# A change to a kernel

A Trainium2 kernel in Tile for eight cores. Each change is traced through the code before it is run; then its result is given, and at the end why.

## The inputs

From the reference program:

~~~python
D_MODEL = 1024
BATCH = 1
SEQ = 256
DEPTH = 2
GRID_W = 64
CTX_LEN = 256
HEAD_DIM = 64
D_MIX = D_MODEL
CONV_CH = D_MIX // 4
NA_HEADS = (3 * D_MIX // 8) // HEAD_DIM
NA_DIM = NA_HEADS * HEAD_DIM
SW_HEADS = (D_MIX - CONV_CH - NA_DIM) // HEAD_DIM
SW_KV_HEADS = 2
SW_DIM = SW_HEADS * HEAD_DIM
SW_KV_DIM = SW_KV_HEADS * HEAD_DIM
CONV_WIDTH = 3
NA_WIN_R = 8
NA_WIN_C = 16
NA_QB = 16
NA_KB = NA_QB + NA_WIN_C
SW_RADIUS = 128
SW_BLOCK = 128
ROPE_THETA = 10000.0
D_FF = 2816
N_EXPERTS = 8
TOP_K = 2
D_FF_EXPERT = 3584
N_DENSE = (DEPTH + 1) // 2
N_MOE = DEPTH // 2
EPS = 1e-6
NEG_INF = -1e30
Q_SPLITS = [CONV_CH, 2 * CONV_CH, 3 * CONV_CH, 3 * CONV_CH + NA_DIM]
KV_OFF = 3 * CONV_CH + NA_DIM + SW_DIM
KV_SPLITS = [NA_DIM, 2 * NA_DIM, 2 * NA_DIM + SW_KV_DIM]
KV_WIDTH = 2 * NA_DIM + 2 * SW_KV_DIM
D_IN = KV_OFF + KV_WIDTH
kernel_name = "hybrid_ctxprefix_conv_natten_swa_moe"
_drawn_inputs = setup_float32
def setup_float32(seed: int = 0) -> dict:
    key = jax.random.key(0)
    ks = iter(jax.random.split(key, 24))
    def nrm(shape, scale):
        return jax.random.normal(next(ks), shape, jnp.float32) * scale
    return {
        'x': nrm((BATCH, SEQ, D_MODEL), 1.0),
        'c': nrm((BATCH, D_MODEL), 1.0),
        'ctx': nrm((BATCH, CTX_LEN, D_MODEL), 1.0),
        'c_ctx': nrm((D_MODEL,), 1.0),
        'w_ada': nrm((DEPTH, D_MODEL, 6 * D_MODEL), 0.5 * D_MODEL ** -0.5),
        'b_ada': nrm((DEPTH, 6 * D_MODEL), 0.02),
        'g_norm1': 1.0 + nrm((DEPTH, D_MODEL), 0.02),
        'g_norm2': 1.0 + nrm((DEPTH, D_MODEL), 0.02),
        'w_in': nrm((DEPTH, D_MODEL, D_IN), D_MODEL ** -0.5),
        'conv_w': nrm((DEPTH, CONV_WIDTH, CONV_CH), CONV_WIDTH ** -0.5),
        'na_rpb': nrm((DEPTH, NA_HEADS, 2 * NA_WIN_R - 1, 2 * NA_WIN_C - 1), 0.1),
        'sw_sink': nrm((DEPTH, SW_HEADS), 0.5),
        'g_mix': 1.0 + nrm((DEPTH, D_MIX), 0.02),
        'w_out': nrm((DEPTH, D_MIX, D_MODEL), D_MIX ** -0.5),
        'ffn_w_gate': nrm((N_DENSE, D_MODEL, D_FF), D_MODEL ** -0.5),
        'ffn_w_up': nrm((N_DENSE, D_MODEL, D_FF), D_MODEL ** -0.5),
        'ffn_w_down': nrm((N_DENSE, D_FF, D_MODEL), D_FF ** -0.5),
        'w_router': nrm((N_MOE, D_MODEL, N_EXPERTS), D_MODEL ** -0.5),
        'moe_w_gate': nrm((N_MOE, N_EXPERTS, D_MODEL, D_FF_EXPERT), D_MODEL ** -0.5),
        'moe_w_up': nrm((N_MOE, N_EXPERTS, D_MODEL, D_FF_EXPERT), D_MODEL ** -0.5),
        'moe_w_down': nrm((N_MOE, N_EXPERTS, D_FF_EXPERT, D_MODEL), D_FF_EXPERT ** -0.5),
        'g_final': 1.0 + nrm((D_MODEL,), 0.02),
    }
def setup_float32(seed=0):
    import zlib
    import numpy as np
    out = dict(_drawn_inputs(seed))
    spreads = {}
    factors = {'g_norm1': 3.727,
     'g_norm2': 3.225,
     'na_rpb': 8.0,
     'sw_sink': 8.0,
     'g_mix': 4.162,
     'g_final': 2.737}
    for name, (base, spread) in spreads.items():
        noise = np.random.default_rng([zlib.crc32(name.encode()), seed]).standard_normal(out[name].shape)
        drawn = base * np.exp(spread * noise) if base else spread * noise
        out[name] = __import__('jax').numpy.asarray(drawn.astype(out[name].dtype))
    for name, factor in factors.items():
        out[name] = (out[name] * factor).astype(out[name].dtype)
    return out
def setup_inputs():
    return {k: jnp.asarray(v).astype(jnp.bfloat16) for k, v in setup_float32(0).items()}
~~~

## The kernel

This version passes the check below. Parts that the changes do not touch are left out, as marked.

~~~python
import numpy as np
import ml_dtypes
import concourse.bass as bass
from concourse import mybir
from contextlib import ExitStack
BF = mybir.dt.bfloat16
F16 = mybir.dt.float16
F32 = mybir.dt.float32
I16 = mybir.dt.int16
I32 = mybir.dt.int32
U32 = mybir.dt.uint32
ALU = mybir.AluOpType
# ... lines 13 to 31 left out
def _masks():
    q = np.arange(256)
    cq, ck = (q % 64)[:, None], (q % 64)[None, :]
    cs = np.clip(cq - 8, 0, 48)
# ... lines 36 to 43 left out
def _tables():
    t = np.arange(256)
    inv = (10000.0 ** (-np.arange(16, dtype=np.float32) / 16)).astype(np.float32)
    row = (t // 64).astype(np.float32)[:, None] * inv
# ... lines 48 to 59 left out
def _packed():
    rev = np.zeros((128, 128), np.float32)
    rot = np.zeros((128, 128), np.float32)
    for qq in range(128):
        i, c = qq // 64, qq % 64
        rev[64 * (1 - i) + 63 - c, qq] = 1.0
        if qq % 32 < 16:
            rot[qq + 16, qq] = -1.0
# ... lines 68 to 73 stand in the diff
    out = outs[0]
# ... lines 75 to 80 stand in the diff
        NW = 11
        pp = es.enter_context(tc.psum_pool(name="psum", bufs=1))
        ET = mybir.EngineType
# ... lines 84 to 92 left out
        def big(shape, dt, name):
            return wk.tile(shape, dt, name=name, tag="ring", bufs=NW)
        la = wk.tile([128, 10240], I16, name="la", tag="la", bufs=1)
        la_at = [0]
        def la_tile(cols, dt):
            n = cols * mybir.dt.size(dt) // 2
            v = la[:, la_at[0]:la_at[0] + n]
            la_at[0] += n
            assert la_at[0] <= 10240
            return v if dt == I16 else v.bitcast(dt)
        chunks = []
        DEPTH_DMA = 4
        def bulk(dst, src):
            ins_ = Q.dma_start(out=dst, in_=src)
            if len(chunks) >= DEPTH_DMA:
                tc.add_manual_dep(ins_.ins, chunks[-DEPTH_DMA].ins.name, mybir.DependencyInfo(mybir.DependencyClass.Sync, mybir.DependencyReason.DATA), reason="a short DMA queue in front of the exchanges")
            chunks.append(ins_)
        ccb = cp.tile([128, 2], BF, name="ccb")
        wada = {}
        xt = {}
        Q.dma_start(out=ccb[:, 0:1], in_=ins["c"].rearrange("o p -> p o"))
        S.dma_start(out=ccb[:, 1:2], in_=ins["c_ctx"][:].unsqueeze(1))
        S.preload_act_table_set("natural_log_exp_and_others")
        wada[0, 0] = big([128, 2048], BF, "wada00")
        Q.dma_start(out=wada[0, 0][:], in_=ins["w_ada"][0, :, 0:2048])
        xt[0] = big([128, 2, 1024], BF, "xt0")
        Q.dma_start(out=xt[0][:], in_=ins["x"][0].rearrange("(t p) f -> p t f", p=128))
        pk = cp.tile([128, 512], BF, name="pk")
        Q.dma_start(out=pk[:], in_=d_pk[:, :])
        identb, rev, tri, rot = (pk[:, 128 * i:128 * i + 128] for i in range(4))
        rows1 = cp.tile([96, 128], BF, name="rows1")
        S.dma_start(out=rows1[:], in_=ins["b_ada"].rearrange("l (b c) -> (l b) c", c=128))
        rows2 = cp.tile([40, 128], BF, name="rows2")
        S.dma_start(out=rows2[0:16, :], in_=ins["g_norm1"].rearrange("l (b c) -> (l b) c", c=128))
        S.dma_start(out=rows2[16:32, :], in_=ins["g_norm2"].rearrange("l (b c) -> (l b) c", c=128))
        S.dma_start(out=rows2[32:40, :], in_=ins["g_final"].rearrange("(b c) -> b c", c=128))
        zb = cp.tile([128, 512], BF, name="zb")
        V.memset(zb[:], 0.0)
        epst = cp.tile([128, 1], F32, name="epst")
        V.memset(epst[:], EPS)
        onef = cp.tile([128, 1], F32, name="onef")
        V.memset(onef[:], 1.0)
        onesb = cp.tile([128, 1], BF, name="onesb")
# ... lines 136 to 143 stand in the diff
                T.matmul(wbank[:], lhsT=zb[:, 0:128], rhs=zb[:], start=True, stop=True)
        pid = nc.partition_id()
        s = pid % 2
# ... lines 147 to 149 left out
        s1 = (1 - s).with_bounds(min_val=0, max_val=1)
        cex = cp.tile([128, 2], F32, name="cex")
        S.activation(cex[:], ccb[:], ACT.Exp, scale=-1.0)
        V.tensor_scalar_add(cex[:], cex[:], 1.0)
        V.reciprocal(cex[:], cex[:])
        cact = cp.tile([128, 2], F16, name="cact")
        V.tensor_tensor(out=cact[:], in0=cex[:], in1=ccb[:], op=ALU.mult)
        hA = p * 3 + s * 2
        hB = p * 3 + 1
# ... lines 159 to 165 stand in the diff
                v = flat[bass.ds(off, 1)]
                for j in range(2):
                    ap = bass.AP(tensor=v.tensor, offset=v.offset + 31 * j - 48, ap=[[1, 64], [31, 4], [1, 64]])
                    eng.dma_start(out=f[64 * j:64 * j + 64], in_=ap)
                rpf[l, u] = f
        win = [None, None]
        WQ, WK, WC, WV = 0, 128, 256, 352
        def load_win(l):
            w = win[l] = big([128, 8, 480], BF, f"win{l}")
            src = ins["w_in"][l].rearrange("(k p) c -> p k c", p=128)
            def ld(lo, n, off, mx):
                off = off.with_bounds(min_val=0, max_val=mx)
                if l:
                    bulk(w[:, :, lo:lo + n], src[:, :, bass.ds(off, n)])
                else:
# ... lines 181 to 186 stand in the diff
            ld(WV, 64, 1920 + b * 192 + s * 128 + a * (512 - b * 128 - s * 128), 2496)
            ld(WV + 64, 64, 1984 + b * 192 + a * (448 - b * 128), 2496)
            for j in range(3):
                ld(WC + 32 * j, 32, 256 * j + pid * 32, 256 * j + 224)
            yield
        tab = la_tile(516, F32)
        cos, sin = tab[:, 0:256], tab[:, 256:512]
        f8, fsk, osk = tab[:, 512:513], tab[:, 513:514], tab[:, 514:515]
        mask2 = cp.tile([128, 2, 256], BF, name="mask2")
        xt[1] = big([128, 2, 1024], BF, "xt1")
# ... lines 197 to 205 stand in the diff
            n_coll[0] += 1
            with tc.collective(replica_groups=RG, shared_outs=[dst], sems=1, stream=f"s{n_coll[0]}") as cc:
                (r,) = cc.sems
                if rearrange:
                    inc = cc.remote_dma_broadcast_einops(dst, src, remote_sem=r, rearrange="R p S f -> S p R f")
                else:
                    inc = cc.remote_dma_broadcast_einops(dst, src, remote_sem=r, repeat="R p f -> S p R f")
# ... lines 213 to 220 left out
        def ada_gather(pt, n):
            src = wk.tile([128, 2 * n], F32, name="adasrc", tag="adasrc", bufs=1)
# ... lines 223 to 247 left out
        G.dma_start(out=gmc[:], in_=ins["g_mix"][:, bass.ds(pid * 32, 32)].rearrange("l c -> c l"))
        G.dma_start(out=wrt[:], in_=ins["w_router"][0].rearrange("(k p) e -> p k e", p=128))
# ... lines 250 to 262 left out
        ident = cp.tile([128, 128], F16, name="ident")
        identf = cp.tile([128, 128], F32, name="identf")
# ... lines 265 to 268 left out
        xres = {st: cp.tile([128, 256], F32, name=f"xres{st}") for st in range(2)}
        xTp = {}
        aall = cp.tile([128, 8, 2], F32, name="aall")
        def rstd(ssum_ap, n, inv_n, nm):
            ln = wk.tile([128, n], F32, name="ln" + nm, tag="rst_l", bufs=3)
            S.activation(ln[:], ssum_ap, ACT.Ln, scale=inv_n, bias=epst[:])
            r = wk.tile([128, n], F32, name="r" + nm, tag=f"rst_r{n}", bufs=4)
            S.activation(r[:], ln[:], ACT.Exp, scale=-0.5)
            return r, ln
        def sumsq_v(st):
            V.tensor_tensor_reduce(out=junk2, in0=xt[st][:, 0, :], in1=xt[st][:, 0, :], scale=1.0, scalar=0.0, op0=ALU.mult, op1=ALU.add, accum_out=ssx[:, st, 0:1])
        def sumsq_s(st):
# ... lines 281 to 301 stand in the diff
            yy[st] = y
        def own_residual(st):
            pt = pst()
            for t in range(2):
                T.matmul(pt[:, t * 128:(t + 1) * 128], lhsT=xt[st][:, t, bass.ds(pid * 128, 128)], rhs=identb, start=True, stop=True)
            V.tensor_copy(xres[st][:], pt[:, 0:256])
# ... lines 308 to 310 left out
        def split(r, n, nm):
            hl = wk.tile([128, 2, n], BF, name="hl" + nm, tag=f"hl{n}", bufs=2)
            V.tensor_copy(hl[:, 0, :], r)
            V.tensor_tensor(out=hl[:, 1, :], in0=r, in1=hl[:, 0, :], op=ALU.subtract)
            return hl
        def bcast(hl, cols, pt):
            for i, c in enumerate(cols):
                for h in range(2):
                    T.matmul(pt[:, i * 128:(i + 1) * 128], lhsT=hl[:, h, c:c + 1].to_broadcast([128, 128]), rhs=identb, start=h == 0, stop=h == 1)
# ... lines 320 to 333 stand in the diff
            S.copy(Rb[st][:], pt[:, 0:256])
# ... lines 335 to 341 stand in the diff
        def shift_rows(l, j, w_ap, n):
            pt = mm()
            for k in range(8):
                T.matmul(pt[0:64, 0:n], lhsT=shz[l, j][:, k, :], rhs=w_ap[:, k, :], start=k == 0, stop=k == 7)
            br = la_tile(n, F16)
            S.copy(br[0:64, :], pt[0:64, 0:n])
            return br
        brow = {}
        bias = {}
# ... lines 351 to 357 stand in the diff
                T.matmul(pt[:, 0:256], lhsT=rev, rhs=rpf[l, u][:].rearrange("p r c -> p (r c)"), start=True, stop=True)
# ... lines 359 to 365 stand in the diff
            kT[l] = wk.tile([128, 512], F16, name=f"kT{l}", tag="kT", bufs=1)
            vv[l] = wk.tile([128, 4, 128], F16, name=f"vv{l}", tag="vv", bufs=1)
        def proj(l, st, c0, M):
            pt = mm()
            for k in range(8):
                T.matmul(pt[0:M, 0:256], lhsT=win[l][:, k, c0:c0 + M], rhs=yy[st][:, k, 0:256], start=k == 0, stop=l == 0 and k == 7)
            return pt
# ... lines 373 to 375 left out
        def proj_v(l, st):
            pv = mm()
# ... lines 378 to 384 left out
        def put_v(l, st, pv):
            if l == 0:
                S.copy(vv[l][:, 2 * st:2 * st + 2, :], pv[:, 0:256].rearrange("p (t c) -> p t c", t=2))
            else:
                for t in range(2):
                    S.activation(vv[l][:, 2 * st + t, :], pv[:, t * 128:(t + 1) * 128], ACT.Copy, scale=rcol[st][:, t:t + 1])
# ... lines 391 to 401 left out
        def rope_sum(q16, pr, outs_):
            t1 = wk.tile([128, 256], F32, name="rt1", tag="rt1", bufs=1)
            V.tensor_tensor(out=t1[:], in0=q16[:], in1=cos, op=ALU.mult)
            t2 = wk.tile([128, 256], F32, name="rt2", tag="rt2", bufs=1)
# ... lines 406 to 412 left out
        def conv_in(l, st, pc):
            e = wk.tile([32, 2, 256], F32, name="cvx", tag=f"snd{st}", bufs=1)
            S.copy(e[:, 0, :], pc[64:96, 0:256])
            S.copy(e[:, 1, :], pc[32:64, 0:256])
            if l:
                for j in (0, 0, 1):
                    G.tensor_tensor(out=e[:, j, :], in0=e[:, j, :], in1=Rb[st][0:32, :], op=ALU.mult)
            u = ucv[st]
            V.tensor_tensor(out=u[:, 1:257], in0=pc[0:32, 0:256], in1=e[:, 0, :], op=ALU.mult)
            return pc, u, e
        def conv_taps(l, st, pc, u, e):
# ... lines 424 to 426 left out
            V.tensor_tensor(out=y[:], in0=pc[0:32, 256:512], in1=e[:, 1, :], op=ALU.mult)
            return y
        def conv_out(l, y, pay, po):
            for hh in range(2):
                S.activation(pay[64 + 32 * hh:96 + 32 * hh, 128:256], y[:, 128 * hh:128 * hh + 128], ACT.Copy, scale=gmcf[:, l:l + 1])
            sq = wk.tile([32, 256], BF, name="cvsq", tag="cvsq", bufs=1)
# ... lines 433 to 439 stand in the diff
        def mixer(l, st, qo, conv, fill):
            nk = 4 if st == 0 else 2
# ... lines 442 to 444 left out
            payi = wk.tile([128, 264], I16, name="pay", tag=f"pay{st}", bufs=1)
            pay = payi[:].bitcast(F16)
            po = pss()
# ... lines 448 to 453 left out
            def soft(u):
                negm = wk.tile([128, 1], F32, name="negm", tag="negm", bufs=4)
                V.tensor_tensor_reduce(out=spt[u][:, c0:512], in0=pS[u][:, 0:W], in1=bias[l, u] if st == 0 else zb[:, 0:256],
                                       scale=-0.125, scalar=nsink[:, u // 2, l:l + 1], op0=ALU.add, op1=ALU.min, accum_out=negm[:])
# ... lines 458 to 471 left out
            def values(u):
                for kt in range(nk):
                    T.matmul(po[rows[u], qc[u]], lhsT=vv[l][:, (kt if st == 0 else 2 + kt), rows[u]], rhs=PT[u][:, kt * 128:(kt + 1) * 128], start=kt == 0, stop=kt == nk - 1)
# ... lines 475 to 477 left out
            soft(1)
            fill()
# ... lines 480 to 492 stand in the diff
            g_ = gm[:, l:l + 1]
            sq = wk.tile([128, 256], BF, name="asq", tag="asq", bufs=2)
            S.activation(sq[0:64, :], po[0:64, 0:256], ACT.Square)
            V.tensor_scalar_mul(pay[0:64, 0:256], po[0:64, 0:256], g_[0:64])
            fill()
# ... lines 498 to 500 left out
            T.matmul(po[:, 257:258], lhsT=sq[0:64, 128:256], rhs=onesb[0:64, :], start=True, stop=True)
            T.matmul(po[:, 256:257], lhsT=sq[:, 0:128], rhs=onesb[:], start=True, stop=True)
            p32 = payi[:, 256:264].bitcast(F32)
            V.tensor_copy(p32[:, 2:4], po[:, 258:260])
            V.tensor_copy(p32[:, bass.ds(s1, 1)], po[:, 257:258])
            V.tensor_copy(p32[:, bass.ds(s, 1)], po[:, 256:257])
# ... lines 507 to 524 stand in the diff
            V.tensor_copy(gcol[:], colsT[:].rearrange("p (g k) -> p g k", k=8)[:, :, bass.ds(pid, 1)].rearrange("p g o -> p (g o)"))
        def own_ada(l, j0, j1):
            V.tensor_copy(adao[l][:, j0:j1, :],
                          ada[l][:].rearrange("p (j f) t -> p j f t", j=6)[:, j0:j1, bass.ds(pid, 1), :].rearrange("p j o t -> p j (o t)"))
# ... lines 529 to 532 left out
        def outproj(l, st, mx, fill):
            w = wout[l]
            sv = mx[:, :, 256:264].bitcast(F32)
            ms = wk.tile([128, 3, 2], F32, name="ms", tag="ms", bufs=2)
            V.tensor_reduce(ms[:, 0, :], sv[:, :, 2:4].rearrange("p r c -> p c r"), axis=AX.X, op=ALU.add)
            V.tensor_reduce(ms[:, 1:3, :], sv[:, :, 0:2].rearrange("p (g q) c -> p g c q", g=2), axis=AX.X, op=ALU.add)
            r, _ = rstd(ms[:].rearrange("p g c -> p (g c)"), 6, 1.0 / 384, "o")
            hl = split(r[:], 6, "o")
            m16 = mx[:].bitcast(F16)
            res = []
# ... lines 543 to 549 stand in the diff
            bcast(hl, range(4), p1)
            S.copy(R[:, 0:512], p1[:])
            for g in range(2):
                po = mm()
                for blk in range(2):
                    for i in range(4):
# ... lines 556 to 578 stand in the diff
            sq = wk.tile([128, 256], BF, name="xsq", tag="xsq", bufs=2)
            S.activation(sq[:], xres[st][:], ACT.Square)
            V.tensor_scalar_mul(y[:, 0:256], xres[st][:], acol)
            pt = pst()
            for t in range(2):
                T.matmul(pt[:, t:t + 1], lhsT=sq[:, t * 128:(t + 1) * 128], rhs=onesb[:], start=True, stop=True)
            V.tensor_copy(yi[:, 256:260].bitcast(F32), pt[:, 0:2])
            yai = wk.tile([128, 8, 260], I16, name="yall", tag=f"yall{st}", bufs=1)
            gather(yai[:], yi[:])
            yy[st] = yai[:].bitcast(F16)
            return yai
# ... lines 590 to 601 left out
        class Ffn:
# ... lines 603 to 605 left out
            def gate_up(self, m):
                st = self.st
                r0 = 32 * st
                M = 128 if m < 2 else 96
# ... lines 610 to 618 left out
                R = Rb[st]
                g_ = wk.tile([128, 256], F32, name="fgn", tag="fgn", bufs=2)
                V.tensor_tensor(out=g_[0:M, :], in0=pg[0:M, 0:256], in1=R[0:M, :], op=ALU.mult)
                e_ = wk.tile([128, 256], F32, name="fex", tag="fex", bufs=2)
# ... lines 623 to 627 left out
            def down(self):
                st = self.st
                snd = wk.tile([128, 8, 256], F16, name="snd", tag=f"snd{st}", bufs=1)
                for f2 in range(4):
                    pd = mm()
                    for ff in range(2):
                        f = 2 * f2 + ff
                        for m in range(3):
                            M = 128 if m < 2 else 96
# ... lines 637 to 645 left out
            def reduce(self):
                st = self.st
                pa = mm()
                for r in range(8):
                    T.matmul(pa[:, 0:256], lhsT=ident[:], rhs=self.rcv[:, r, :], start=r == 0, stop=r == 7)
# ... lines 651 to 672 stand in the diff
            if j < 2:
                gu = big([128, 4, 896], BF, f"gu{j}")
                for c0, nm in ((0, "moe_w_gate"), (448, "moe_w_up")):
                    src = ins[nm][0, e].rearrange("(k p) f -> p k f", p=128)
                    for h in range(2):
                        bulk(gu[:, 2 * h:2 * h + 2, c0:c0 + 448], src[:, 4 * j + 2 * h:4 * j + 2 * h + 2, :])
                ew[e, j] = gu
            else:
                wd = big([128, 3, 1024], BF, "wd")
                src = ins["moe_w_down"][0, e]
# ... lines 683 to 686 left out
        def load_pieces(q0, q1):
            for q in range(q0, min(q1, 24)):
                load_piece(q)
        def small(shape, nm, dt=F32):
# ... lines 691 to 693 left out
        route = Route()
        def route_consts():
# ... lines 696 to 701 left out
            hl = split(ada[1][:, 24:32, 0], 8, "sh")
# ... lines 703 to 712 left out
            route.sw = cp.tile([128, 8], F32, name="swr")
# ... lines 714 to 717 left out
        def send_tok(diag, extra, nm):
# ... lines 719 to 738 left out
            R, _ = rstd(st[:, :, extra], 2, 1.0 / 1024, nm)
            return ya[:].bitcast(F16), st, R
        def receive_tokens():
            ya, st, R = route.ya, route.st, route.R
# ... lines 743 to 751 left out
            V.tensor_copy(ixf[:], ix[:, :, 0:2])
            e1, e2 = small([128, 2, 8], "e1"), small([128, 2, 8], "e2")
# ... lines 754 to 770 stand in the diff
            V.tensor_copy(cnt[0:1, 8:16], pq[0:1, 8:16])
            lp = small([128, 2, 8], "lp")
            V.scalar_tensor_tensor(lp[:].rearrange("p t e -> p (t e)"), in0=pq[:, 16:32], scalar=1.0,
                                   in1=sl[:, :, 0:8], op0=ALU.add, op1=ALU.mult)
            base = small([128, 8], "bs")
            V.tensor_copy(base[:], pq[:, 8:16])
# ... lines 777 to 783 left out
        def gates():
# ... lines 785 to 789 left out
            t1 = small([128, 2], "gt1")
# ... lines 791 to 794 left out
        def combine_matrix():
# ... lines 796 to 798 left out
            sj = small([128, 2, 2], "sj")
            for j, e_ in ((0, route.e1), (1, route.e2)):
                m_ = small([128, 2, 8], f"sjm{j}")
                V.tensor_tensor(out=m_[:], in0=ap_[:], in1=e_[:], op=ALU.mult)
                V.tensor_reduce(sj[:, j, :], m_[:], axis=AX.X, op=ALU.add)
            sg = wk.tile([128, 4, 256], F16, name="sg", tag="mx0", bufs=1)
# ... lines 805 to 812 stand in the diff
                for t in range(2):
                    T.matmul(pt[:, t * 128:(t + 1) * 128], lhsT=gt[:, t, j * 128:(j + 1) * 128], rhs=ident[:], start=True, stop=True)
                V.tensor_copy(sg[:, j, :], pt[:, 0:256])
            route.sg = sg
# ... lines 817 to 822 left out
        def experts():
            PE_, AC_, DV_ = mybir.EngineType.PE, mybir.EngineType.Activation, mybir.EngineType.DVE
# ... lines 825 to 835 left out
            def prep(e):
                n = nc.values_load(route.cnt[0:1, e:e + 1], engines=[PE_, AC_], min_val=1, max_val=256, skip_runtime_bounds_check_because=why)
                base = nc.values_load(route.cnt[0:1, 8 + e:9 + e], engines=[AC_, DV_], min_val=256 if e == 7 else 0, max_val=512, skip_runtime_bounds_check_because=whyb)
# ... lines 839 to 843 left out
                regs[e] = (r1, a1, a2, base)
            def gather_e(e):
# ... lines 846 to 852 stand in the diff
                    for kk in range(2):
                        k = 2 * k2 + kk
                        for t in range(2):
                            T.matmul(P[:, kk, :].shape_from_register(r1), lhsT=route.h2t[:, t, k, :], rhs=oh[:, t, :].shape_from_register(r1), start=t == 0, stop=t == 1)
                    S.activation(hg[:, 2 * k2:2 * k2 + 2, :].shape_from_register(a2), P.shape_from_register(a2), ACT.Copy)
            def gate_up(e):
                r1, a1, a2, _ = regs[e]
                gu = (ew[e, 0], ew[e, 1])
                hg, act, s_ = hgs[e % 2], act2[e % 2], sact[e % 2]
                Ps = [b_[:].rearrange("p (a c) -> p a c", a=2) for b_ in banks[0:4]]
                where = [(0, 0), (0, 1), (1, 0), (1, 1), (2, 0), (2, 1), (3, 0)]
                for u, (bk, half) in enumerate(where):
                    for k in range(8):
                        T.matmul(Ps[bk][:, half, :].shape_from_register(r1), lhsT=gu[k // 4][:, k % 4, u * 128:u * 128 + 128], rhs=hg[:, k, :].shape_from_register(r1), start=k == 0, stop=k == 7)
                    if u == 1:
                        S.activation(s_[64:128, 0:2, :].shape_from_register(a2), Ps[0][0:64].shape_from_register(a2), ACT.Silu)
                        S.activation(s_[0:64, 1:3, :].shape_from_register(a2), Ps[0][64:128].shape_from_register(a2), ACT.Silu)
                    if u == 3:
                        S.activation(s_[64:128, 2:4, :].shape_from_register(a2), Ps[1][0:64].shape_from_register(a2), ACT.Silu)
                        S.activation(s_[0:64, 3, :].shape_from_register(a1), Ps[1][64:128, 0, :].shape_from_register(a1), ACT.Silu)
                        V.tensor_tensor(out=act[0:64, 3, :], in0=Ps[1][64:128, 1, :], in1=s_[64:128, 0, :], op=ALU.mult)
                    if u == 5:
                        V.tensor_tensor(out=act[:, 0:2, :], in0=Ps[2], in1=s_[:, 1:3, :], op=ALU.mult)
                    if u == 6:
                        V.tensor_tensor(out=act[:, 2, :], in0=Ps[3][:, 0, :], in1=s_[:, 3, :], op=ALU.mult)
            def down(e):
                r1, a1, a2, base = regs[e]
# ... lines 880 to 909 left out
        def finish():
# ... lines 911 to 922 left out
            ya, _, R = send_tok(route.dgf[:], 0, "f")
# ... lines 924 to 927 left out
        def filler(*work):
            todo = list(work)
            def fill(n=1):
                for _ in range(n):
                    if todo:
                        todo.pop(0)()
            fill.rest = lambda: fill(len(todo))
            return fill
# ... lines 936 to 942 stand in the diff
        T.matmul(bps2[:, 0:40], lhsT=rows2[:], rhs=identb[0:40, 0:40], start=True, stop=True)
# ... lines 944 to 991 stand in the diff
            for dst, sl in q_outs(hold["q"]):
                V.tensor_copy(dst, pq[:, sl])
        def ctx_c():
            hold["c"] = conv_in(0, 1, proj(0, 1, WC, 96))
        def ada01():
# ... lines 997 to 1007 stand in the diff
                bulk(wada[1, i][:, 1536 * h:1536 * h + 1536], ins["w_ada"][1, :, 3072 * i + 1536 * h:3072 * i + 1536 * h + 1536])
# ... lines 1009 to 1018 stand in the diff
            own_cols()
            own_ada(0, 2, 6)
            hold["a20"] = a_own(0, 4, 2, "a20")
        def brows_g():
# ... lines 1023 to 1066 stand in the diff
        pq_ = proj(1, 0, WQ, 128)
        norm_rows(0, hlx)
        close(1, 0, WK, 128, pk_)
        close(1, 0, WQ, 128, pq_)
        qk = rope_in(1, pk_)
        qq_ = rope_in(1, pq_)
        pv = proj_v(1, 0)
# ... lines 1074 to 1077 left out
        yc = send_norm(1, a11[:, 1:2])
        prq = rope_rot(qq_)
        qx = q_tile(0)
        rope_sum(qq_, prq, q_outs(qx))
        pcx = proj(1, 0, WC, 96)
        close(1, 0, WC, 96, pcx)
        cvx = conv_in(1, 0, pcx)
        make_bias(1)
        route_consts()
        dummy(6)
        hlc = norm_cols(1, yc, "c1")
        pkc = proj(1, 1, WK, 128)
        norm_rows(1, hlc)
        close(1, 1, WK, 128, pkc)
# ... lines 1092 to 1103 stand in the diff
        dummy(6)
        receive_tokens()
        gates()
        experts()
        finish()
~~~

## The check

Each version is built for the chip and then run in the instruction-level simulator with its race detector on. The run must end, and the outputs must be finite and agree with the reference within bounds. A version can fail by a data race, a semaphore race, a deadlock, NaN or inf, wrong values, a read of memory that it has not written, or a refusal by the build. The simulator fills memory that was never written with NaN and refuses most reads of bytes that still belong to an earlier tile. Tile gives a tile its slot at its first write; tiles of one tag take their slots in the order in which the code first writes them, while other ready work may be reordered; a deadlock over slots is found when the kernel is built. The race detector takes semaphore waits and drains, with what follows from them, as order. Queue order serves between TensorE's matmuls and transposes, except in the row-tile case below; on another engine it does not order a compute instruction's write after an earlier compute instruction's read, whatever the distance. It also counts as data races, when nothing orders them, two engines on one PSUM bank and 32-partition quadrant, reads included; two matmuls from different row tiles of one tiling mode into one bank and quadrant; and two Pool instructions in which different Q7 cores both read or both write the same 16 partitions, the cores being counted from each operand's start partition. A wait on an engine's compute instruction covers its earlier compute instructions. Most reads of SBUF or PSUM bytes last written under another tensor's name are refused, padding included.

## Change 1, to the kernel above

~~~diff
--- before.py
+++ after.py
@@ -68,6 +68,12 @@
         else:
             rot[qq - 16, qq] = 1.0
     return np.concatenate([np.eye(128), rev, np.triu(np.ones((128, 128)), 1), rot], axis=1).astype(ml_dtypes.bfloat16)
+def _moe_consts():
+    row = np.concatenate([np.arange(512).astype(np.float16).view(np.int16),
+                          np.arange(1, 257).astype(ml_dtypes.bfloat16).view(np.int16),
+                          np.ones(128, ml_dtypes.bfloat16).view(np.int16),
+                          np.tile(np.arange(8), 2).astype(np.float32).view(np.int16)])
+    return np.tile(row, (128, 1))
 def kernel(tc, ins, outs):
     nc = tc.nc
     V, S, G, T, Q = nc.vector, nc.scalar, nc.gpsimd, nc.tensor, nc.sync
@@ -75,6 +81,7 @@
     d_pk = nc.inline_tensor(_packed(), name="c_pk")
     d_tab = nc.inline_tensor(_tables(), name="c_tab")
     d_mask = nc.inline_tensor(_masks(), name="c_mask")
+    d_moe = nc.inline_tensor(_moe_consts(), name="c_moe")
     with ExitStack() as es:
         cp = es.enter_context(tc.sbuf_pool(name="const", bufs=1))
         wk = es.enter_context(tc.sbuf_pool(name="work", bufs=2))
@@ -136,8 +143,13 @@
         V.memset(onesb[:], 1.0)
         ones15 = cp.tile([128, 1], BF, name="ones15")
         V.memset(ones15[:], 1.5)
-        rmsz = cp.tile([128, 2, 64], F32, name="rmsz")
-        V.memset(rmsz[:], 0.0)
+        wout = [cp.tile([128, 8, 128], BF, name=f"wout{l}") for l in range(2)]
+        wcv = cp.tile([128, 8, 2, 128], BF, name="wcv")
+        V.memset(wcv[64:128], 0.0)
+        NT = 4
+        wd3 = [cp.tile([128, 1024], BF, name=f"wd3{i}") for i in range(NT)]
+        for t_ in wd3:
+            V.memset(t_[64:128, :], 0.0)
         wbank = ps("w", 1)
         def dummy(n):
             for _ in range(n):
@@ -159,7 +171,7 @@
         rpf = {}
         def load_rpb(l, eng):
             for u, (h, blk) in enumerate(((hA, s), (hA, s1), (hB, s))):
-                f = wk.tile([128, 4, 64], BF, name=f"rpf{l}{u}", tag=f"rpf{u}", bufs=1)
+                f = wk.tile([128, 4, 64], BF, name=f"rpf{l}{u}", tag=f"rpf{l}{u}", bufs=1)
                 h6 = (h - a * 6).with_bounds(min_val=0, max_val=5)
                 off = (h6 * 465 + (6 - 2 * blk) * 31).with_bounds(min_val=0, max_val=5 * 465 + 6 * 31)
                 flat = ins["na_rpb"][l].rearrange("h r c -> (h r c)")
@@ -181,6 +193,7 @@
                     Q.dma_start(out=w[:, :, lo:lo + n], in_=src[:, :, bass.ds(off, n)])
             ld(WK, 64, 1536 + b * 192 + s * 128 + a * (768 - b * 128 - s * 128), 2368)
             ld(WK + 64, 64, 1600 + b * 192 + a * (704 - b * 128), 2368)
+            yield
             ld(WQ, 64, 768 + p * 192 + s * 128, 1472)
             ld(WQ + 64, 64, 832 + p * 192, 1472)
             yield
@@ -197,9 +210,10 @@
         w0 = load_win(0)
         next(w0)
         Q.dma_start(out=xt[1][:], in_=ins["ctx"][0].rearrange("(t p) f -> p t f", p=128))
+        next(w0)
         Q.dma_start(out=tab, in_=d_tab[bass.ds(a, 1)].rearrange("o p c -> p (o c)"))
+        Q.dma_start(out=mask2[:], in_=d_mask[bass.ds((a * 2 + s).with_bounds(min_val=0, max_val=3), 1)].rearrange("o p (u t) -> p (o u) t", u=2))
         next(w0)
-        Q.dma_start(out=mask2[:], in_=d_mask[bass.ds((a * 2 + s).with_bounds(min_val=0, max_val=3), 1)].rearrange("o p (u t) -> p (o u) t", u=2))
         load_rpb(0, G)
         n_coll = [0]
         def gather(dst, src, rearrange=False):
@@ -281,21 +295,23 @@
             S.activation(junk, xt[st][:, 1, :], ACT.Square, accum_out=ssx[:, st, 1:2])
         def first_diag(st):
             r, _ = rstd(ssx[:, st, :], 2, 1.0 / 1024, f"f{st}")
-            d = wk.tile([128, 2, 128], F16, name="fdg", tag="fdg", bufs=2)
-            for t in range(2):
-                V.tensor_scalar_mul(d[:, t, :], ident[:], r[:, t:t + 1])
+            d = wk.tile([128, 2, 2, 128], F16, name="fdg", tag="fdg", bufs=1)
+            for t in range(2):
+                V.tensor_scalar_mul(d[:, t, 0, :], ident[:], r[:, t:t + 1])
+                V.scalar_tensor_tensor(d[:, t, 1, :], in0=ident[:], scalar=r[:, t:t + 1], in1=d[:, t, 0, :], op0=ALU.mult, op1=ALU.subtract)
             return d
         def transposes(st, d):
             xTp[st] = [mm() for _ in range(4)]
             for k in range(8):
                 for t in range(2):
-                    T.matmul(xTp[st][k // 2][:, (k % 2) * 256 + t * 128:(k % 2) * 256 + t * 128 + 128], lhsT=xt[st][:, t, k * 128:(k + 1) * 128], rhs=d[:, t, :], start=True, stop=True)
-        def modulate_first(st):
+                    for h in range(2):
+                        T.matmul(xTp[st][k // 2][:, (k % 2) * 256 + t * 128:(k % 2) * 256 + t * 128 + 128], lhsT=xt[st][:, t, k * 128:(k + 1) * 128], rhs=d[:, t, h, :], start=h == 0, stop=h == 1)
+        def modulate_first(st, on_act=(1, 3, 5, 7)):
             yi = wk.tile([128, 8, 260], I16, name="yfirst", tag=f"yall{st}", bufs=1)
             y = yi[:].bitcast(F16)
             for k in range(8):
                 src = xTp[st][k // 2][:, (k % 2) * 256:(k % 2) * 256 + 256]
-                if k % 2:
+                if k in on_act:
                     S.activation(y[:, k, 0:256], src, ACT.Identity, scale=aall[:, k, st:st + 1], bias=ada[0][:, k, st:st + 1])
                 else:
                     V.tensor_scalar(y[:, k, 0:256], in0=src, scalar1=aall[:, k, st:st + 1], scalar2=ada[0][:, k, st:st + 1], op0=ALU.mult, op1=ALU.add)
@@ -320,14 +336,18 @@
         def norm_cols(st, yai, nm):
             ssum = wk.tile([128, 2], F32, name="ssum", tag="ssum", bufs=2)
             V.tensor_reduce(ssum[:], yai[:, :, 256:260].bitcast(F32).rearrange("p r c -> p c r"), axis=AX.X, op=ALU.add)
-            r, ln = rstd(ssum[:], 2, 1.0 / 1024, nm)
-            S.activation(rmsz[:, :, 32 * st], ln[:], ACT.Exp, scale=0.5)
+            ln = wk.tile([128, 2], F32, name="ln" + nm, tag="rst_l", bufs=3)
+            S.activation(ln[:], ssum[:], ACT.Ln, scale=1.0 / 1024, bias=epst[:])
+            r = wk.tile([128, 4], F32, name="r" + nm, tag="rst_r4", bufs=4)
+            S.activation(r[:, 0:2], ln[:], ACT.Exp, scale=-0.5)
+            S.activation(r[:, 2:4], ln[:], ACT.Exp, scale=0.5)
             rcol[st] = r
-            return split(r[:], 2, "n")
+            return split(r[:], 4, "n")
         def norm_rows(st, hl):
             pt = pst()
             for t in range(2):
-                T.matmul(pt[32 * st:32 * st + 1, 256 + t * 128:256 + (t + 1) * 128], lhsT=rmsz[:, t, 32 * st:32 * st + 1], rhs=identf[:], start=True, stop=True)
+                for h in range(2):
+                    T.matmul(pt[32 * st:32 * st + 1, 256 + t * 128:256 + (t + 1) * 128], lhsT=hl[:, h, 2 + t:3 + t], rhs=identb, start=h == 0, stop=h == 1)
             bcast(hl, (0, 1), pt)
             S.copy(row16[st][32 * st:32 * st + 1, :], pt[32 * st:32 * st + 1, 256:512])
             Rb[st] = wk.tile([128, 256], F32, name="Rb", tag=f"Rb{st}", bufs=1)
@@ -335,7 +355,7 @@
         shz = {}
         for l, j in ((0, 3), (1, 0)):
             shz[l, j] = la_tile(512, F16).rearrange("p (k c) -> p k c", k=8)
-            G.memset(shz[l, j], 0.0)
+            V.memset(shz[l, j], 0.0)
         def set_shift(l, j):
             for st in range(2):
                 V.tensor_copy(shz[l, j][:, :, 32 * st], ada[l][:, 8 * j:8 * j + 8, st])
@@ -351,7 +371,7 @@
         for u in range(3):
             for l in range(2):
                 bias[l, u] = la_tile(512, BF) if l == 0 else bias[0, u]
-            G.memset(bias[0, u][:, 256:512], 0.0)
+            V.memset(bias[0, u][:, 256:512], 0.0)
         def make_bias(l):
             for u, half in ((0, 0), (1, 1), (2, 0)):
                 pt = pst()
@@ -359,7 +379,7 @@
                 V.scalar_tensor_tensor(bias[l, u][:, 0:256], in0=pt[:, 0:256], scalar=f8, in1=mask2[:, half, :], op0=ALU.mult, op1=ALU.add)
         ucv = [cp.tile([32, 258], F16, name=f"ucv{st}") for st in range(2)]
         for st in range(2):
-            G.memset(ucv[st][:], 0.0)
+            V.memset(ucv[st][:], 0.0)
         kT = {}
         vv = {}
         def kv_tiles(l):
@@ -433,7 +453,7 @@
             S.activation(sq[:], y[:], ACT.Square)
             for t in range(2):
                 T.matmul(po[:, 258 + t:259 + t], lhsT=sq[:, t * 128:(t + 1) * 128], rhs=ones15[0:32, :], start=True, stop=True)
-        spt = [cp.tile([128, 516], F32, name=f"sp{u}") for u in range(3)]
+        spt = [la_tile(516, F32) for u in range(3)]
         def set_sinks(l):
             for u in range(3):
                 V.tensor_copy(spt[u][:, 512:513], nsink[:, u // 2, l:l + 1])
@@ -480,13 +500,11 @@
             diag(0)
             turn(0)
             soft(2)
-            fill()
             y = conv_taps(l, st, *conv())
             diag(1)
             turn(1)
             conv_out(l, y, pay, po)
             values(0)
-            fill()
             diag(2)
             turn(2)
             values(1)
@@ -507,18 +525,16 @@
             mx = wk.tile([128, 8, 264], I16, name="mx", tag=f"mx{st}", bufs=1)
             gather(mx[:], payi[:])
             return mx
-        wout = [None, None]
         def load_wout(l):
-            w = wout[l] = big([128, 8, 3, 128], BF, f"wout{l}")
-            G.memset(w[:, :, 1:3, :], 0.0)
+            w = wout[l]
             src = ins["w_out"][l]
             hv = src[256:1024, :].rearrange("(g h c) f -> c g h f", h=3, c=64)
             for ss in range(2):
-                bulk(w[0:64, ss::2, 0, :], hv[:, :, 2 * ss, :])
-                bulk(w[64:128, ss::2, 0, :], hv[:, :, 1, :])
-            yield
+                bulk(w[0:64, ss::2, :], hv[:, :, 2 * ss, :])
+                bulk(w[64:128, ss::2, :], hv[:, :, 1, :])
+        def load_wcv(l):
             for hh in range(2):
-                bulk(w[64 + 32 * hh:96 + 32 * hh, :, 1 + hh, :], src[0:256, :].rearrange("(r c) f -> c r f", c=32))
+                bulk(wcv[64 + 32 * hh:96 + 32 * hh, :, hh, :], ins["w_out"][l, 0:256, :].rearrange("(r c) f -> c r f", c=32))
         adao = [cp.tile([128, 6, 2], F32, name=f"adao{l}") for l in range(2)]
         gcol = cp.tile([128, 5], F32, name="gcol")
         def own_cols():
@@ -543,7 +559,7 @@
             pc = mm()
             for half in range(2):
                 for rr in range(8):
-                    T.matmul(pc[:, half * 128:half * 128 + 128], lhsT=w[:, rr, 1 + half, :], rhs=m16[:, rr, 128:256], start=rr == 0, stop=rr == 7)
+                    T.matmul(pc[:, half * 128:half * 128 + 128], lhsT=wcv[64:128, rr, half, :], rhs=m16[64:128, rr, 128:256], start=rr == 0, stop=rr == 7)
             res.append(pc)
             R = wk.tile([128, 768], F32, name="R", tag="R", bufs=1)
             p1 = pst()
@@ -556,23 +572,20 @@
                         rr = 4 * g + i
                         K = 128 if rr % 2 == blk else 64
                         cs = slice(0, 128) if rr % 2 == blk else slice(128, 256)
-                        T.matmul(po[:, blk * 128:blk * 128 + 128], lhsT=w[0:K, rr, 0, :], rhs=m16[0:K, rr, cs], start=i == 0, stop=i == 3)
+                        T.matmul(po[:, blk * 128:blk * 128 + 128], lhsT=w[0:K, rr, :], rhs=m16[0:K, rr, cs], start=i == 0, stop=i == 3)
                 res.append(po)
                 if g == 0:
                     p2 = pst()
                     bcast(hl, range(4, 6), p2)
                     S.copy(R[:, 512:768], p2[:, 0:256])
             fill()
-            acc = wk.tile([128, 256], F32, name="oacc", tag="oacc", bufs=1)
-            t1 = wk.tile([128, 256], F32, name="ot1", tag="ot1", bufs=2)
             g1 = adao[l][:, 2, st:st + 1]
-            V.tensor_tensor(out=acc[:], in0=res[0][:, 0:256], in1=R[:, 0:256], op=ALU.mult)
-            V.tensor_tensor(out=t1[:], in0=res[1][:, 0:256], in1=R[:, 256:512], op=ALU.mult)
-            V.tensor_tensor(out=acc[:], in0=acc[:], in1=t1[:], op=ALU.add)
-            V.scalar_tensor_tensor(acc[:], in0=acc[:], scalar=g1, in1=xres[st][:], op0=ALU.mult, op1=ALU.add)
-            t2 = wk.tile([128, 256], F32, name="ot2", tag="ot1", bufs=2)
-            V.tensor_tensor(out=t2[:], in0=res[2][:, 0:256], in1=R[:, 512:768], op=ALU.mult)
-            V.scalar_tensor_tensor(xres[st][:], in0=t2[:], scalar=g1, in1=acc[:], op0=ALU.mult, op1=ALU.add)
+            m_ = [wk.tile([128, 256], F32, name=f"om{i}", tag=("fgn", "fgn", "fex")[i], bufs=2) for i in range(3)]
+            for i in range(3):
+                V.tensor_tensor(out=m_[i][:], in0=res[i][:, 0:256], in1=R[:, 256 * i:256 * i + 256], op=ALU.mult)
+            V.tensor_tensor(out=m_[0][:], in0=m_[0][:], in1=m_[1][:], op=ALU.add)
+            V.scalar_tensor_tensor(xres[st][:], in0=m_[2][:], scalar=g1, in1=xres[st][:], op0=ALU.mult, op1=ALU.add)
+            V.scalar_tensor_tensor(xres[st][:], in0=m_[0][:], scalar=g1, in1=xres[st][:], op0=ALU.mult, op1=ALU.add)
         def send_norm(st, acol):
             yi = wk.tile([128, 260], I16, name="ysrc", tag=f"ysrc{st}", bufs=1)
             y = yi[:].bitcast(F16)
@@ -651,22 +664,11 @@
                 t = wk.tile([128, 256], F32, name="ffr", tag="ffr", bufs=1)
                 V.tensor_tensor(out=t[:], in0=pa[:, 0:256], in1=Rb[st][:], op=ALU.mult)
                 V.scalar_tensor_tensor(xres[st][:], in0=t[:], scalar=adao[0][:, 5, st:st + 1], in1=xres[st][:], op0=ALU.mult, op1=ALU.add)
-        iota0 = cp.tile([128, 512], F16, name="iota0")
-        iota1 = cp.tile([128, 256], BF, name="iota1")
-        iota8 = cp.tile([128, 2, 8], F32, name="iota8")
-        onesq = cp.tile([128, 128], BF, name="onesq")
-        NT = 4
-        wd3 = [cp.tile([128, 1024], BF, name=f"wd3{i}") for i in range(NT)]
-        def moe_consts():
-            iota_i = wk.tile([128, 512], I32, name="iota_i", tag="mx1", bufs=1)
-            G.iota(iota_i[:], pattern=[[1, 512]], base=0, channel_multiplier=0)
-            G.tensor_copy(iota0[:], iota_i[:])
-            G.tensor_scalar_add(iota1[:], iota_i[:, 0:256], 1.0)
-            for t in range(2):
-                G.tensor_copy(iota8[:, t, :], iota_i[:, 0:8])
-            G.memset(onesq[:], 1.0)
-            for t_ in wd3:
-                G.memset(t_[:], 0.0)
+        moec = cp.tile([128, 928], I16, name="moec")
+        iota0 = moec[:, 0:512].bitcast(F16)
+        iota1 = moec[:, 512:768].bitcast(BF)
+        onesq = moec[:, 768:896].bitcast(BF)
+        iota8 = moec[:, 896:928].bitcast(F32).rearrange("p (t e) -> p t e", t=2)
         ew = {}
         def load_piece(q):
             e, j = divmod(q, 3)
@@ -754,17 +756,17 @@
             l1, l2 = small([128, 2, 8], "l1"), small([128, 2, 8], "l2")
             sl = small([128, 2, 16], "sl", BF)
             ib = [ixf[:, :, j:j + 1].to_broadcast([128, 2, 8]) for j in range(2)]
-            V.tensor_tensor(out=e1[:], in0=iota8[:], in1=ib[0], op=ALU.is_equal)
-            V.tensor_tensor(out=e2[:], in0=iota8[:], in1=ib[1], op=ALU.is_equal)
+            V.tensor_tensor(out=e1[:], in0=iota8, in1=ib[0], op=ALU.is_equal)
+            V.tensor_tensor(out=e2[:], in0=iota8, in1=ib[1], op=ALU.is_equal)
             V.tensor_tensor(out=sl[:, :, 0:8], in0=e1[:], in1=e2[:], op=ALU.add)
-            V.tensor_tensor(out=l1[:], in0=iota8[:], in1=ib[0], op=ALU.is_gt)
-            V.tensor_tensor(out=l2[:], in0=iota8[:], in1=ib[1], op=ALU.is_gt)
+            V.tensor_tensor(out=l1[:], in0=iota8, in1=ib[0], op=ALU.is_gt)
+            V.tensor_tensor(out=l2[:], in0=iota8, in1=ib[1], op=ALU.is_gt)
             V.tensor_tensor(out=sl[:, :, 8:16], in0=l1[:], in1=l2[:], op=ALU.add)
             pq = pst()
             for t in range(2):
-                T.matmul(pq[:, 0:16], lhsT=onesq[:], rhs=sl[:, t, :], start=t == 0, stop=t == 1)
+                T.matmul(pq[:, 0:16], lhsT=onesq, rhs=sl[:, t, :], start=t == 0, stop=t == 1)
             T.matmul(pq[:, 16:24], lhsT=tri, rhs=sl[:, 0, 0:8], start=True, stop=True)
-            T.matmul(pq[:, 24:32], lhsT=onesq[:], rhs=sl[:, 0, 0:8], start=True, stop=False)
+            T.matmul(pq[:, 24:32], lhsT=onesq, rhs=sl[:, 0, 0:8], start=True, stop=False)
             T.matmul(pq[:, 24:32], lhsT=tri, rhs=sl[:, 1, 0:8], start=False, stop=True)
             cnt = small([1, 16], "cnt", I32)
             V.tensor_scalar(cnt[0:1, 0:8], in0=pq[0:1, 0:8], scalar1=1.0, scalar2=None, op0=ALU.max)
@@ -805,8 +807,8 @@
             gt = wk.tile([128, 2, 512], F16, name="gtm", tag="mx1", bufs=1)
             gu_ = wk.tile([128, 512], F16, name="gtu", tag="R", bufs=1)
             for t in range(2):
-                V.tensor_scalar(gt[:, t, :], in0=iota0[:], scalar1=sj[:, 0, t:t + 1], scalar2=g[:, 0, t:t + 1], op0=ALU.is_equal, op1=ALU.mult)
-                V.tensor_scalar(gu_[:], in0=iota0[:], scalar1=sj[:, 1, t:t + 1], scalar2=g[:, 1, t:t + 1], op0=ALU.is_equal, op1=ALU.mult)
+                V.tensor_scalar(gt[:, t, :], in0=iota0, scalar1=sj[:, 0, t:t + 1], scalar2=g[:, 0, t:t + 1], op0=ALU.is_equal, op1=ALU.mult)
+                V.tensor_scalar(gu_[:], in0=iota0, scalar1=sj[:, 1, t:t + 1], scalar2=g[:, 1, t:t + 1], op0=ALU.is_equal, op1=ALU.mult)
                 V.tensor_tensor(out=gt[:, t, :], in0=gt[:, t, :], in1=gu_[:], op=ALU.add)
             for j in range(4):
                 pt = pst()
@@ -846,7 +848,7 @@
                 r1, a1, a2, _ = regs[e]
                 oh = wk.tile([128, 2, 256], BF, name="oh", tag="P", bufs=3)
                 for t in range(2):
-                    V.tensor_scalar(oh[:, t, :], in0=iota1[:], scalar1=route.lp[:, t, e:e + 1], scalar2=None, op0=ALU.is_equal)
+                    V.tensor_scalar(oh[:, t, :], in0=iota1, scalar1=route.lp[:, t, e:e + 1], scalar2=None, op0=ALU.is_equal)
                 hg = hgs[e % 2]
                 for k2 in range(4):
                     P = pst()[:].rearrange("p (a c) -> p a c", a=2)
@@ -936,7 +938,7 @@
         def nothing(n=1):
             pass
         kv_tiles(0)
-        dummy(5)
+        dummy(4)
         bps = pst()
         T.matmul(bps[:, 0:96], lhsT=rows1[:], rhs=identb[0:96, 0:96], start=True, stop=True)
         bps2 = pst()
@@ -944,48 +946,47 @@
         sumsq_s(0)
         sumsq_v(0)
         V.tensor_copy(ident[:], identb)
-        d = first_diag(0)
         V.tensor_copy(badaT[:], bps[:, 0:96])
         V.tensor_copy(colsT[:], bps2[:, 0:40])
-        V.tensor_copy(identf[:], identb)
-        dummy(2)
+        d = first_diag(0)
+        dummy(3)
         transposes(0, d)
         ada_recv(0, 0, 16, d00)
         V.scalar_tensor_tensor(aall[:], in0=ada[0][:, 8:16, :], scalar=1.0, in1=colsT[:, 0:8].unsqueeze(2).to_broadcast([128, 8, 2]), op0=ALU.add, op1=ALU.mult)
         modulate_first(0)
-        dummy(2)
         pk_ = proj(0, 0, WK, 128)
         qk = rope_in(0, pk_)
-        pq_ = proj(0, 0, WQ, 128)
         sumsq_s(1)
         sumsq_v(1)
+        pq_ = proj(0, 0, WQ, 128)
         prk = rope_rot(qk)
+        d = first_diag(1)
         qq_ = rope_in(0, pq_)
         pv = proj_v(0, 0)
         prq = rope_rot(qq_)
+        pcx = proj(0, 0, WC, 96)
+        put_v(0, 0, pv)
         rope_sum(qk, prk, [(kT[0][:, 0:256], slice(0, 256))])
-        d = first_diag(1)
-        put_v(0, 0, pv)
         transposes(1, d)
+        cvx = conv_in(0, 0, pcx)
         qx = q_tile(0)
         rope_sum(qq_, prq, q_outs(qx))
-        modulate_first(1)
+        modulate_first(1, (0, 1, 3, 5, 7))
         make_bias(0)
         set_sinks(0)
         pkc = proj(0, 1, WK, 128)
         S.copy(kT[0][:, 256:512], pkc[:, 0:256])
-        wo = load_wout(0)
-        next(wo)
+        load_wout(0)
+        load_wcv(0)
         for i in range(2):
             wada[0, 1 + i] = big([128, 2048], BF, f"wada0{1 + i}")
             for h in range(2):
                 bulk(wada[0, 1 + i][:, 1024 * h:1024 * h + 1024], ins["w_ada"][0, :, 2048 * (1 + i) + 1024 * h:2048 * (1 + i) + 1024 * h + 1024])
-        next(wo, None)
         load_ffn()
+        bulk(moec[:], d_moe[:, :])
         hold = {}
-        def v_and_conv_x():
+        def v_ctx():
             put_v(0, 1, proj_v(0, 1))
-            hold["cx"] = conv_in(0, 0, proj(0, 0, WC, 96))
         def ctx_q():
             pq = proj(0, 1, WQ, 128)
             hold["q"] = q_tile(1)
@@ -997,11 +998,14 @@
             pt = mm()
             ada_mm(pt, 16, 0, 32, lambda i: (wada[0, i // 16], (i % 16) * 128))
             hold["d01"] = ada_gather(pt, 32)
-        fill = filler(v_and_conv_x, ctx_q)
-        mxx = mixer(0, 0, qx, lambda: hold["cx"], fill)
+        fill = filler(v_ctx)
+        mxx = mixer(0, 0, qx, lambda: cvx, fill)
+        ctx_q()
+        ctx_c()
         ada01()
         own_residual(0)
         own_residual(1)
+        V.tensor_copy(identf[:], identb)
         for i in range(2):
             wada[1, i] = big([128, 3072], BF, f"wada1{i}")
             for h in range(2):
@@ -1009,10 +1013,9 @@
         w1 = load_win(1)
         next(w1)
         next(w1)
-        wo = load_wout(1)
-        next(wo)
-        next(wo, None)
-        load_pieces(0, 1)
+        load_rpb(1, Q)
+        load_wout(1)
+        load_pieces(0, 3)
         def after_ada01():
             ada_recv(0, 16, 48, hold["d01"])
             set_shift(0, 3)
@@ -1023,44 +1026,43 @@
             brow["g"] = shift_rows(0, 3, fw["g"], 352)
         def brows_u():
             brow["u"] = shift_rows(0, 3, fw["u"], 352)
-        fill = filler(ctx_c, nothing, after_ada01, brows_g, brows_u)
+        fill = filler(after_ada01, brows_g)
         mxc = mixer(0, 1, hold["q"], lambda: hold["c"], fill)
-        fill.rest()
         set_sinks(1)
-        load_rpb(1, G)
-        moe_consts()
         def ada1():
             pt = mm()
             ada_mm(pt, 0, 0, 48, lambda i: (wada[1, i // 24], (i % 24) * 128))
             hold["d1"] = ada_gather(pt, 48)
+        load_pieces(3, 5)
         outproj(0, 0, mxx, nothing)
         yx = send_norm(0, hold["a20"][:, 0:1])
-        dummy(6)
-        outproj(0, 1, mxc, nothing)
-        yc = send_norm(1, hold["a20"][:, 1:2])
-        load_pieces(1, 4)
-        ada1()
+        brows_u()
+        dummy(3)
         hlx = norm_cols(0, yx, "x2")
         fx = Ffn(0, hlx)
         fx.gate_up(0)
+        outproj(0, 1, mxc, nothing)
+        yc = send_norm(1, hold["a20"][:, 1:2])
+        load_wcv(1)
         fx.gate_up(1)
         fx.gate_up(2)
         hlc = norm_cols(1, yc, "c2")
         fc = Ffn(1, hlc)
         fc.gate_up(0)
         fx.down()
+        fc.gate_up(1)
+        ada1()
+        fc.gate_up(2)
+        load_pieces(5, 7)
+        fx.reduce()
         ada_recv(1, 0, 48, hold["d1"])
         set_shift(1, 0)
         own_ada(1, 0, 6)
         a11 = a_own(1, 1, 1, "a11")
-        fc.gate_up(1)
-        fc.gate_up(2)
-        load_pieces(4, 6)
-        brow[1] = shift_rows(1, 0, win[1], 480)
-        fx.reduce()
         yx = send_norm(0, a11[:, 0:1])
         fc.down()
-        load_pieces(6, 9)
+        load_pieces(7, 10)
+        brow[1] = shift_rows(1, 0, win[1], 480)
         kv_tiles(1)
         hlx = norm_cols(0, yx, "x1")
         pk_ = proj(1, 0, WK, 128)
@@ -1092,12 +1094,11 @@
         V.tensor_tensor(out=kT[1][:, 256:512], in0=pkc[:, 0:256], in1=Rb[1][:], op=ALU.mult)
         pvc = proj_v(1, 1)
         put_v(1, 1, pvc)
-        load_pieces(9, 10)
+        load_pieces(10, 11)
         fill = filler(lambda: dummy(3), lambda: dummy(2), lambda: dummy(2), lambda: dummy(2))
         mxx = mixer(1, 0, qx, lambda: cvx, fill)
         dummy(14)
         outproj(1, 0, mxx, nothing)
-        load_pieces(10, 11)
         dummy(6)
         route.ya, route.st, route.R = send_tok(route.da[:], 8, "m")
         expert_banks()
~~~

### Trace

1. The diff, in order:
 - `_moe_consts`/`d_moe`: a host table of 512+256+128+32 = 928 int16 columns.
 - `wout`, `wcv`, `wd3`: become constant-pool tiles with upper-half memsets; `rmsz` goes.
 - `rpf`: tag per layer.
 - `load_win`: an extra `yield` after the WK loads; the `w0` calls and the `mask2` load are re-spaced.
 - `first_diag`/`transposes`: high and low fp16 parts, `fdg` `[128,2,2,128]`, bufs=1.
 - `norm_cols`/`norm_rows`: four-column `r`, tags `rst_r4` and `hl4`.
 - Several memsets move from G to V; `spt` moves into `la`.
 - Mixer: two `fill()` calls go.
 - `load_wout`/`load_wcv` split; `outproj` reads `wcv[64:128]` and accumulates through `fgn`/`fex`.
 - `moec` replaces the iotas.
 - The main sequence is reordered: projections, fillers, piece loads, `ada1`, `load_rpb(1, Q)`, `identf`.

2. The constant row. Columns 0:512 are fp16 0..511, 512:768 bf16 1..256, 768:896 bf16 ones, 896:928 sixteen fp32 values. The four slices match, and byte offset 1792 is a multiple of 4. `bulk(moec[:], d_moe[:, :])` writes it before `receive_tokens`. Closed.

3. `wd3` now clears only partitions 64:128. An expert has 448 columns of gate on each core: 3·128 + 64. `act[0:64, 3, :]` is the fourth chunk, so 64 rows of down weights fit in 0:64. The load lines 683 to 686 are left out. The printed shapes agree with a load of 0:64.

4. `wout` and `wcv`. `w[0:64, ss::2, :]` and `w[64:128, ss::2, :]` for ss = 0, 1 cover all 8 `rr` on all partitions. For `wcv`, hh=0 fills partitions 64:96 of plane 0 and hh=1 fills 96:128 of plane 1; `V.memset(wcv[64:128], 0.0)` supplies the rest. The matmul takes both operands from 64:128, so the row position agrees. All 16 matmuls into `pc` sit on one row tile, so no two of them meet from different row tiles in that bank. `load_wcv(1)` stands after `outproj(0, 1, ...)`, so its write follows the last layer-0 reader as a tracked dependency. Closed.

5. The split diagonal. `ident*r - d0` is the rounding residue. For each 128-column piece h=0 starts and h=1 accumulates directly after it. The Trainium skill's PSUM page says a start clears bits over the bank but not data, so finished neighbours survive. `fdg` with one buffer: the second `first_diag` follows `transposes(0, d)` in the code. Closed.

6. `norm_rows`. `hl[:, h, 2 + t:3 + t]` holds exp(+0.5 ln), i.e. the rms, as two bf16 parts against `identb`. The two matmuls of each t are adjacent, and `bcast` starts its groups only afterwards in columns 0:256. `rcol` keeps 1/rms in columns 0:2. Closed.

7. PSUM slots in the new opening. Does `pcx`, held until `conv_taps` in the mixer, block `transposes(1, d)` with its four `mm` tiles? The definition of `mm` is left out. With four slots, three tiles take the others; `modulate_first(1, ...)` k=0 and 1 read only the first transposed bank and can run as soon as it is ready, freeing a slot for the fourth. No cycle follows from the printed lines.

8. `la` columns from printed users: 1032 (tab) + 1024 (shz) + 1184 (brow 352+352+480) + 1536 (bias) + 3096 (spt) = 7872, under 10240. Unprinted users remain unknown.

9. Fillers. Two printed `fill()` calls remain in the mixer: after `soft(1)` and after the `pay` multiply. `filler(v_ctx)` runs `v_ctx` before `values(0)`. `filler(after_ada01, brows_g)` is exhausted by two calls, so `brow["g"]` exists; `brows_u()` is called outright. Closed.

10. Ring. First writes, as far as printed, run wada00, xt0, win0/xt1, wada01/02, the ffn weights, wada10/11, win1, then the pieces. `wout` no longer draws slots. Pieces 0 to 2 follow the last reads of xt0, xt1 and win0. Piece 10 follows `proj_v(1, 1)`, the last printed `win[1]` reader. No cycle appears.

11. `load_win` as a generator. What does each `next` reach now? First: `ld(WK, 64, ...)`, `ld(WK + 64, ...)`, stop at the new `yield`. Second: `ld(WQ, ...)`, `ld(WQ + 64, ...)`, stop. Third: `ld(WV, ...)`, `ld(WV + 64, ...)`, three `ld(WC + 32 * j, ...)`, final `yield`. Before the change there were two stops, and two calls completed a layer.
 - For `w0` the new code has `next(w0)` before the `ctx` load, one after it, and one after `mask2`: three calls, all 480 columns loaded.
 - For `w1` the hunk shows `w1 = load_win(1)`, `next(w1)`, `next(w1)`, then `load_rpb(1, Q)`. That is two calls.

12. Is there a third `next(w1)` elsewhere? The region from there through `kv_tiles(1)` and `proj(1, 0, WK, 128)` is printed and has none. Lines 1074 to 1077 are left out, but they stand after `proj_v(1, 0)` and so could not serve the earlier readers. So in `win1` columns 0:256 of each k are written (WK 0..127 having offset WQ=0 and WK=128 between them), while WC 256..351 and WV 352..479 are not.

13. The first reader. `brow[1] = shift_rows(1, 0, win[1], 480)` runs `rhs=w_ap[:, k, :]` for k = 0..7. At k=0 it reads columns 0..479; 256..479 have no writer under the name `win1`, 448 bytes per partition. The same holds at k=4 and k=7. The slot comes from the ring after earlier tiles such as `wada00`, so the bytes are either an earlier tile's or never written; the simulator refuses the former, and the latter is also a read of unwritten memory. `proj_v(1, 0)` and `proj(1, 0, WC, 96)` would meet the same gap later.

14. Remaining: `identf` is now written after `own_residual(1)`; its printed use in `norm_rows` is gone, and any early uses would be in left-out lines. `rpf` with per-layer tags removes a wait. The new `om` tiles use `fgn` twice and `fex` once, with two buffers each, so the three live tiles fit.

15. Weighing. The missing third advance of `w1` is certain on every schedule and comes ahead of any value comparison. The `la` total and `identf` are only possibilities resting on unseen lines. The forecast is a refused read of `win1` columns 256:480 in layer 1's `shift_rows`.

Verdict before the run: it reads memory that it has not written, or goes out of bounds (chance of passing: 3 in 100).

### Result

The version read memory that it had not written, or went out of bounds.

~~~text
concourse.bass_interp.WorkerFailure: Worker process crashed during simulation: 1 (exit code 1), 2 (exit code 1), 3 (exit code 1), 4 (exit code 1), 6 (exit code 1), 8 (exit code 1)
Worker 1 raised RuntimeError: Attempt to read data for sbuf tensor win1_703 (id: 116) accessed memory that's potentially conflicting with
- wada00_110 (line 101, id: 8)
(The other workers' errors are in this exception's `raised`, and on stderr.)
~~~

## Trying a fix

Steps 11 to 13 found this fault. The message's `win1_703` is the tile that `w1 = load_win(1)` fills, and `wada00_110` is the earlier tile whose bytes its unwritten part still holds. A third `next(w1)` has to be supplied before `shift_rows(1, 0, win[1], 480)`.

~~~diff
--- before.py
+++ after.py
@@ -1014,4 +1014,5 @@
         next(w1)
         next(w1)
+        next(w1)
         load_rpb(1, Q)
         load_wout(1)
~~~

The third call issues both WV loads and the three WC loads, so all 480 columns of `win1` are written before `shift_rows`, `proj_v` and the WC projection read them. The generator has exactly three stops, so no StopIteration arises. The loads go through `bulk`, which adds only links to earlier chunks. What remains is what the first fault hid: later reads and the comparison of values. Chance of passing: 82 in 100.

The patched version passed the check.

The run confirms that the third `next(w1)` is enough for this check; the patched version was not run on a chip. The patch cures the fault: the WV and WC loads that the layer-1 readers need are now issued. It takes back no part of the change, and the finer staging of `w0` stays. Another place would be after `load_rpb(1, Q)` or `load_wout(1)`, still before the layer-1 readers.

## Why change 1 failed

The rule that decides the case comes from the check and the message: the simulator refuses most reads, under a later tile's name, of bytes that still belong to an earlier tile. Before the change, `load_win` had two stops and two `next(w1)` calls issued every load of the tile, which protected these lines. On a chip, layer 1's value and convolution weights would be stale bytes, so the outputs would be wrong (not run).

The trace in hindsight. Steps 11 to 13 decided it. Step 1 is false where it lists `wout` among tiles that "become constant-pool tiles with upper-half memsets": `wcv` and `wd3` get such a memset, `wout` gets none, and `wd3` was already in `cp`. Step 12 is false in its parenthesis where it puts `WK` at 0..127: the WQ loads fill columns 0:128 and the WK loads 128:256. Its range of 0:256 holds. The patched version passed with the `mm` slots, the unseen `la` users, the `wd3` load, `identf` and the ring order as the change left them, so none of these doubts was a fault under this check. Step 3 leaned on left-out load lines, and step 7 assumed four slots for `mm`, whose definition is left out.

To carry over. When a change adds a `yield` to a generator that loads a tile in stages, count the `next` calls of every instance against the new number of stages, and compare the columns written before each reader with those that it reads.
